# A change to a kernel

A Trainium2 kernel in raw Bass. Each change is traced through the code before it is run; then its result is given, and at the end why.

## The inputs

From the reference program:

~~~python
D_MODEL = 1024
BATCH = 1
SEQ = 256
DEPTH = 2
CHUNK = 64
Q_BLOCK = 128
LN_EPS = 1e-5
SB_HEADS = 8
SB_HEAD_DIM = 64
SB_WIDTH = SB_HEADS * SB_HEAD_DIM
RET_HEADS = 4
RET_HEAD_DIM = 128
RET_WIDTH = RET_HEADS * RET_HEAD_DIM
EVEN_IN = 3 * SB_WIDTH + 4 * RET_WIDTH
EVEN_MIX = SB_WIDTH + RET_WIDTH
DIFF_HEADS = 8
DIFF_HEAD_DIM = 64
DIFF_V_DIM = 2 * DIFF_HEAD_DIM
DIFF_QK = DIFF_HEADS * 2 * DIFF_HEAD_DIM
DIFF_VW = DIFF_HEADS * DIFF_V_DIM
ODD_IN = 2 * DIFF_QK + DIFF_VW
N_GROUPS = 4
EXPERTS_PER_GROUP = 8
N_EXPERTS = N_GROUPS * EXPERTS_PER_GROUP
TOP_K = 2
EXPERT_FF = 512
MOE_BLOCK = 128
N_EVEN = (DEPTH + 1) // 2
N_ODD = DEPTH // 2
GRID_W = 64
CTX_LEN = 256
N_MIXERS = 4
EPS = 1e-6
ROPE_THETA = 10000.0
NEG_INF = -1e30
HEAD_DIM = 64
D_FF = -(-(8 * D_MODEL) // (3 * 256)) * 256
SWA_HEADS = D_MODEL // HEAD_DIM
SWA_KV_HEADS = 4
SWA_WINDOW = 128
NA_HEADS = D_MODEL // HEAD_DIM
NA_KH = 8
NA_KW = 16
NA_QCB = 16
NA_SLAB = 2 * NA_KW
MLA_HEADS = 16
MLA_NOPE = 64
def setup_inputs(seed=0):
    out = dict(first_inputs(seed))
    for name, value in second_inputs(seed + 1).items():
        if name != "x":
            out[name + "_2"] = value
    return out
def setup_inputs(seed=0):
    import zlib
    import numpy as np
    out = dict(_drawn_inputs(seed))
    spreads = {}
    factors = {'b_ada': 2.813,
     'ret_gn_g': 8.0,
     'lambda_q1': 3.441,
     'lambda_k1': 5.108,
     'lambda_q2': 3.379,
     'lambda_k2': 4.735,
     'diff_subln_g': 8.0,
     'moe_b_group': 8.0,
     'moe_b_router': 5.877,
     'b_ada_2': 4.385,
     'g_mix_2': 8.0,
     'g_ffn_2': 2.67,
     'swa_g_q_2': 8.0,
     'swa_g_k_2': 8.0,
     'swa_sink_2': 8.0,
     'na_g_q_2': 8.0,
     'na_g_k_2': 8.0,
     'na_rpb_2': 8.0}
    for name, (base, spread) in spreads.items():
        noise = np.random.default_rng([zlib.crc32(name.encode()), seed]).standard_normal(out[name].shape)
        drawn = base * np.exp(spread * noise) if base else spread * noise
        out[name] = __import__('jax').numpy.asarray(drawn.astype(out[name].dtype))
    for name, factor in factors.items():
        out[name] = (out[name] * factor).astype(out[name].dtype)
    return out
~~~

## The kernel

This version passes the check below. Parts that the changes do not touch are left out, as marked.

~~~python
from contextlib import ExitStack
import numpy as np
import concourse.bass as bass
from concourse import mybir
F32 = mybir.dt.float32
I32 = mybir.dt.int32
ALU = mybir.AluOpType
ACT = mybir.ActivationFunctionType
AX_X = mybir.AxisListType.X
P = 128
D = 1024
KT = D // P
S = 256
# ... lines 14 to 16 left out
SB_HEADS, RET_HEADS, DIFF_HEADS = 8, 4, 8
# ... lines 18 to 161 left out
def build(nc, a, out):
    ctx = ExitStack()
    with ctx:
# ... lines 165 to 180 left out
        tiny = sb("tiny", [P, 96])
# ... lines 182 to 195 left out
        after = first[:, 1920:2048]
# ... lines 197 to 199 left out
        o1 = u[:, 1]
# ... lines 201 to 320 left out
        def job(name, tiles, sources=(), release=None):
            tile0[name] = state["t"]
            slot0[name] = len(loads)
            for _ in range(tiles):
                new_tile(state["x"][state["at"] % len(state["x"])])
                state["at"] += 1
            for i, src in enumerate(sources):
                by_tile = release is None or i == len(sources) - 1
                new_load(src, ("tile", state["t"] - 1) if by_tile else ("down", release + i + 1))
# ... lines 330 to 384 left out
                        ctx_tile("S", i)
# ... lines 386 to 388 left out
                        ctx_tile("T", i - 3)
# ... lines 390 to 426 left out
                new_load(v[L - 2, i].rearrange("p (k n) -> p k n", n=D), ("down", (L - 2) * TAIL + i + 1) if i < TAIL
                         else ("tile", state["t"] - 1))
                if L == 2 and 1 <= i < 7:
                    dot_jobs(3, 17 + i, 18 + i)
        job("spread0", 2)
        ada_jobs(0, 0, 2)
        dot_jobs(0, 4, 8)
        job("adafin0a", 1)
        job("even.0", 4, panel(a["even_w_in"][0], 0))
        dot_jobs(0, 8, 12)
        job("even.1", 4, panel(a["even_w_in"][0], 1))
        dot_jobs(0, 12, 16)
        job("sbS0", 4)
        job("even.2", 2, panel(a["even_w_in"][0], 2))
        dot_jobs(0, 16, 18)
        ada_jobs(2, 0, 1)
        job("sbR0", 4)
        job("even.3", 4, panel(a["even_w_in"][0], 3))
        dot_jobs(0, 18, 20)
        ada_jobs(2, 1, 2)
        job("sbO0", 2)
        job("sbS1", 4)
        job("even.4", 4, panel(a["even_w_in"][0], 4))
        dot_jobs(0, 20, 22)
        ada_jobs(2, 2, 3)
        job("sbR1", 4)
        job("even.5", 2, panel(a["even_w_in"][0], 5))
        dot_jobs(0, 22, 24)
        ada_jobs(2, 3, 4)
        job("sbO1", 2)
        job("retS", 4)
        job("even.6", 4, panel(a["even_w_in"][0], 6))
        job("adafin2a", 1)
        job("retO", 4)
        ada_jobs(2, 4, 6)
        job("retM", 2)
        ada_jobs(2, 6, 8)
        job("retV", 2)
        ada_jobs(2, 8, 10)
        ctx_jobs("even")
        ada_jobs(2, 10, 12)
        job("out0.0", 4, panel(a["even_w_out"][0], 0))
        job("adafin2b", 1)
        job("out0.1", 4, panel(a["even_w_out"][0], 1))
        x_banks(X_BANKS)
        ada_jobs(1, 0, 2)
        job("ln0a", 2)
        ada_jobs(1, 2, 4)
        job("adafin1a", 1)
        ctx_jobs("ln0a")
        job("route0", 1 + 4)
        ctx_jobs("route0a")
        job("route0c", 1)
        ctx_jobs("route0b")
        job("route0d", 2)
        expert_jobs(0)
        job("ln0b", 2)
        ctx_jobs("ln0b")
        x_banks(ALL_BANKS)
        for g in range(6):
            job(f"odd.{g}", 2 if g >= 4 else 4, panel(a["odd_w_in"][0], g))
            if g == 0:
                job("spread1", 2)
# ... lines 490 to 504 stand in the diff
            job(f"out1.{g}", 4, panel(a["odd_w_out"][0], g))
        job("adafin3a", 1)
        x_banks(X_BANKS)
        job("ln1a", 2)
        ctx_jobs("ln1a")
        job("route1", 1 + 4)
        ctx_jobs("route1a")
        job("route1c", 1)
        ctx_jobs("route1b")
        job("route1d", 2)
        expert_jobs(1)
        job("ln1b", 2)
        ctx_jobs("ln1b")
        for L in (2, 3):
            w_in = a["swa_w_qkv_2"][0] if L == 2 else a["na_w_qkv_2"][0]
            w_o = a["swa_w_o_2"][0] if L == 2 else a["na_w_o_2"][0]
            job(f"rms{L}a", 1)
            if L == 2:
                ctx_jobs("rms2a")
                assert not todo, todo
                x_banks(ALL_BANKS)
                steps2 = []
                for i in range(10):
                    steps2 += [("in", i)] + [("nrm", i - 1)] * (i >= 1) + [("rot", i - 2)] * (i >= 2)
                steps2 += [("v", 0), ("nrm", 9), ("rot", 8), ("v", 1), ("rot", 9)]
                cuts = [0, steps2.index(("in", 4)), steps2.index(("in", 8)), len(steps2)]
                panels2 = [steps2[cuts[g]:cuts[g + 1]] for g in range(3)]
                for g in range(3):
                    job(f"in2.{g}", len(panels2[g]), panel(w_in, g))
                tile2 = {e: tile0["in2.0"] + n for n, e in enumerate(steps2)}
                job("kswap", 1)
                job("spread2", 2)
            else:
                for g in range(6):
                    job(f"in3.{g}", 4 if g < 2 else 8 if g < 4 else 6, panel(w_in, g))
            for n in range(HQ + 5):
                if n < HQ:
                    job(f"aS{L}.{n}", 2)
                if n >= 6 and n % 2 == 0:
                    job(f"aO{L}.{(n - 6) // 2}", 1)
                if 2 <= n < HQ + 2:
                    job(f"aT{L}.{n - 2}", 2)
            for g in range(2):
                job(f"out{L}.{g}", 4, panel(w_o, g))
            job(f"rms{L}b", 1)
            for g in range(GU_PANELS):
                winograd_jobs(f"gu{L}.{g}", g, panel(a["w_gate_up_2"][L - 2], g))
                if L == 2 and g < 10:
                    dot_jobs(3, 8 + g, 9 + g)
            down_jobs(L)
        SEQ = [(2 * (n // 2) + d, n % 2) for n in range(HQ) for d in range(2)]
        SB0 = {2: DIFF_HEADS, 3: DIFF_HEADS + len(SEQ)}
        NB = {2: 0, 3: 10}
        RMS_N = {2: (5, 6), 3: (7, 8)}
        U_N = {2: (8, 16), 3: (24, 32)}
        MOD_N = {(0, 0): 1, (0, 1): 2, (2, 0): 3, (2, 1): 4, (1, 0): 5, (1, 1): 6, (3, 0): 7, (3, 1): 8}
        SUMMED = {(0, 0): (0, 8), (1, 0): (0, 16), (2, 0): (0, 16), (2, 1): (16, 48), (3, 0): (0, 16)}
        spread_in = [chid.rearrange("p a s -> p (a s)"), X(0, D), chid.rearrange("p a s -> p (a s)")]
        def NT(L, i):
            if L == 2:
                return tile2["nrm", i]
            if i < 8:
# ... lines 567 to 604 left out
        soft_r, soft_w = sem("reciprocals_ready"), sem("second_map_weighted")
        soft_z, soft_e, soft_p = sem("scores_shifted"), sem("exponentials_ready"), sem("probabilities_ready")
# ... lines 607 to 620 left out
        chain_v, chain_a = sem("dve_step"), sem("act_step")
# ... lines 622 to 642 left out
        def T(name, i=0):
            return tile0[name] + i
# ... lines 645 to 723 left out
        def _(pe):
# ... lines 725 to 864 left out
                            one_tile(ctile["S", i], lambda o: [
                                (o[:, S * b:S * b + S], cq[at, i // 2, P * b:P * b + P], keys) for b in range(2)])
                        if i % 2 and i >= 5:
                            pair = (i - 5) // 2
                            is_moved(pe, ctile["T", 2 * pair])
                            is_moved(pe, ctile["T", 2 * pair + 1])
# ... lines 871 to 877 left out
                            t = ctile["T", v]
# ... lines 879 to 922 left out
            def even():
# ... lines 924 to 964 left out
                sb_sums(0)
                project("even.3", rhs, S)
                ada(2, 1, 2)
                sb_values(0)
                sb_scores(1)
                project("even.4", rhs, S)
                ada(2, 2, 3)
                sb_sums(1)
                project_tokens("even.5", 1, 0, 512)
                ada(2, 3, 4)
                sb_values(1)
                for i in range(4):
                    is_moved(pe, T("even.3", i))
                    is_moved(pe, T("even.4", i))
                for h in range(4):
                    one_tile(T("retS", h), lambda o: [
                        (o[:, 0:256], rk[:, h, 0:P], rq[:, h]),
                        (o[:, 256:384], rk[:, h, P:S], rq[:, h, P:S])])
                project("even.6", rhs, S)
                ada_sums(2, "a")
                is_moved(pe, T("even.5", 0))
                is_moved(pe, T("even.5", 1))
                for h in range(4):
                    is_moved(pe, T("retS", h))
                    one_tile(T("retO", h), lambda o: [
                        (o[:, 0:256], rv[:, 0, P * h:P * h + P], ret_p[:, h, 0:256], True, False),
                        (o[:, 128:256], rv[:, 1, P * h:P * h + P], ret_p[:, h, 256:384], False, True)])
                ada(2, 4, 6)
                for h in range(2):
                    is_moved(pe, T("retO", 2 * h + 1))
                    is_moved(pe, T("retO", 2 * h))
                    one_tile(T("retM", h), lambda o: [(o[:, :], ones, ret_o[:, 2 * h:2 * h + 2])])
                ada(2, 6, 8)
                pe.wait_ge(ret_done, 1)
                for h in range(2):
                    one_tile(T("retV", h), lambda o: [(o[:, :], ones, ret_s[:, 2 * h:2 * h + 2])])
                ada(2, 8, 10)
                ctx("even")
                ada(2, 10, 12)
                pe.wait_ge(o_done, 1)
                is_moved(pe, T("sbO1", 1))
                is_moved(pe, T("sbO0", 1))
                is_moved(pe, T("sbO0", 0))
                is_moved(pe, T("sbO1", 0))
                for g in range(2):
                    project(f"out0.{g}", lambda k: o1[:, k], S)
                    if g == 0:
                        ada_sums(2, "b")
                ln_sums("ln0a", 1)
            def odd():
                rhs = modulated(2)
                for g in range(6):
                    if g >= 4:
                        project_tokens(f"odd.{g}", 1, 0, 512)
                    else:
                        project(f"odd.{g}", rhs, S)
                    if g == 0:
                        spread(1)
                pe.wait_ge(lam_p, 1)
                one_tile(T("lam"), lambda o: [(o[:, 0:2], ones, tiny[:, 0:2])])
                for i in range(4):
                    for g in range(4):
                        is_moved(pe, T(f"odd.{g}", i))
# ... lines 1028 to 1034 stand in the diff
                            for m in range(2):
                                at = slice(64 * m, 64 * m + 64)
                                q = dq[at, n, 0:P] if lo == 0 else dq[at, n, P:S]
                                r = mm(maps[m][:, lo:hi], q, dk[at, n, 0:hi - lo])
                                if lo:
# ... lines 1040 to 1047 stand in the diff
                        for c in range(3):
# ... lines 1049 to 1056 stand in the diff
                            (o[:, 128:256], dv[:, 1, P * h:P * h + P], daT[:, h % 2, 256:384], False, True)])
                for i in range(4):
                    pe.wait_ge(ret_done, 2 + i)
                    one_tile(T("dV", i), lambda o: [
                        (o[64 * j:64 * j + 64, 0:S], ones[:, 0:64], dsq[:, 2 * i + j]) for j in range(2)])
                waited = set()
                def broadcast(i):
                    pe.wait_ge(dr_done, i + 1)
                    for j in range(2):
                        one_tile(T("dB", 2 * i + j), lambda o: [
                            (o[:, 0:S], ones[64 * j:64 * j + 64, :], dr[64 * j:64 * j + 64, i])])
                def normed(k):
                    if k not in waited:
                        if k % 2 == 0 and k < 6:
                            broadcast(k // 2 + 1)
                        is_moved(pe, T("dB", k))
                        waited.add(k)
                    return o1[:, k]
                broadcast(0)
                for g in range(2):
                    project(f"out1.{g}", normed, S)
                ada_sums(3, "a")
                ln_sums("ln1a", 3)
            def routing(l):
                m = moe[l]
                ctx(f"ln{l}a")
                rhs = modulated(1 + 2 * l)
                pe.wait_ge(wroute_in, 32 * (l + 1))
                t = T(f"route{l}")
                b = open_tile(t)
                for tb in range(2):
                    for k in range(KT):
                        r = mm(b[:, 36 * tb:36 * tb + 36], rhs(k)[:, P * tb:P * tb + P],
                               wroute[:, 36 * k:36 * k + 36], k == 0, k == KT - 1)
                r.then_inc(filled[bank_of[t]], 1)
                for i in range(4):
                    t = T(f"route{l}", 1 + i)
                    b = open_tile(t)
                    for j in range(4):
                        n = 4 * i + j
                        r = pe.transpose(b[:, P * j:P * j + P], x[:, n % KT, P * (n // KT):P * (n // KT) + P], ident)
                    r.then_inc(filled[bank_of[t]], 1)
                ctx(f"route{l}a")
                pe.wait_ge(route_dve, 2 * l + 1)
                t = T(f"route{l}c")
                ch = route[:, R_CH:R_CH + 64]
                one_tile(t, lambda o: [
                    (o[:, 0:32], K("before"), ch[:, 0:32]),
                    (o[:, 32:64], K("before"), ch[:, 32:64], True, False),
                    (o[:, 32:64], ones, ch[:, 0:32], False, True),
                    (o[:, 64:96], ones, ch[:, 0:32], True, False),
                    (o[:, 64:96], ones, ch[:, 32:64], False, True)])
                ctx(f"route{l}b")
                pe.wait_ge(route_dve, 2 * l + 2)
                for i in range(2):
                    t = T(f"route{l}d", i)
                    b = open_tile(t)
                    for j in range(4):
                        v, tb = 2 * i + j // 2, j % 2
                        at = R_BC + P * (4 * i + j)
                        r = mm(b[:, P * j:P * j + P], route[:, at:at + P], ident)
                    r.then_inc(filled[bank_of[t]], 1)
            def experts(l):
# ... lines 1120 to 1205 left out
            def attention(L):
                for n in range(HQ + 5):
# ... lines 1208 to 1242 left out
                    if 2 <= n < HQ + 2:
                        v = n - 2
                        for d in range(2):
                            t = T(f"aT{L}.{v}", d)
                            z = zbuf[L][(2 * v + d) % 6]
                            pe.wait_ge(soft_p, SB0[L] + 2 * v + d + 1)
# ... lines 1249 to 1431 left out
        def _(act):
# ... lines 1433 to 1478 left out
            def copy_tile(t, o, width, func=ACT.Copy, **kw):
                is_filled(act, t)
                f(o, B(t)[:, 0:width], func, **kw).then_inc(moved[bank_of[t]], 1)
            def ctx(*point):
                for kind, i in points[point]:
# ... lines 1484 to 1499 left out
                    elif kind == "q":
                        copy_tile(ctile[kind, i], cq[:, i], S)
                    elif kind == "k":
                        copy_tile(ctile[kind, i], ck[:, i], S)
                    elif kind == "v":
                        copy_tile(ctile[kind, i], cv[:, i], S)
# ... lines 1506 to 1520 left out
                    elif kind == "swap":
                        copy_tile(ctile[kind, i], cks.rearrange("p a s -> p (a s)"), 512)
                    elif kind == "head":
                        if i < HQ:
                            table(LOGS)
                            act.wait_ge(c_z, i + 1)
                            sm = tiny[:, 16 + 16 * (i % 4):32 + 16 * (i % 4)]
                            t = ctile["S", i]
                            if i >= 4:
                                is_filled(act, ctile["T", i - 4])
                            elif i == 3:
                                is_filled(act, t)
                            for b in range(2):
                                r = f(cz[i % 4][:, S * b:S * b + S], B(t)[:, S * b:S * b + S], ACT.Exp,
                                      bias=sm[:, 4 + b:5 + b], accum_out=sm[:, 6 + b:7 + b])
                            r.then_inc(moved[bank_of[t]], 1)
                            f(sm[:, 8:10], sm[:, 4:6], ACT.Exp, bias=C("sink", i, 1)).then_inc(c_e, 1)
                        if 3 <= i < HQ + 3:
# ... lines 1539 to 1541 left out
                            copy_tile(ctile["T", v], cpT[:, v % 2].rearrange("p a s -> p (a s)"), 512)
                    elif kind == "gate":
# ... lines 1544 to 1546 left out
                        copy_tile(ctile[kind, i], chid[:, i % 4], S, ACT.Silu)
                    elif kind == "k3":
                        copy_tile(ctile[kind, i], nkc[:, i], S)
                        if i % 2:
                            p = i // 2
                            is_moved(act, ctile["k3", i - 1])
                            is_moved(act, ctile["k3", i])
                            if p >= 2:
                                is_filled(act, ctile["nrm3", p - 2])
                            f(cnsq(p), nkc[:, i - 1:i + 1], ACT.Square).then_inc(c_nsq3, 1)
                    elif kind == "nrm3":
                        if i >= 2:
                            act.wait_ge(c_nrm3, i - 1)
                        deviation(ctile[kind, i], crn(i), 512, 64, "eps_rms")
                    elif kind == "v3":
                        at = S * (i // 2)
                        copy_tile(ctile[kind, i], nvc[:, i % 2, at:at + S], S)
            def spread(n):
                for i in range(2):
                    copy_tile(T(f"spread{n}", i), spread_in[n][:, 512 * i:512 * i + 512], 512)
            def pad_heads(t, o0, o1_):
                is_filled(act, t)
                f(o0, B(t)[:, 0:S], ACT.Identity, scale=K("halfcol")[:, 0:1])
                f(o1_, B(t)[:, 0:S], ACT.Identity, scale=K("halfcol")[:, 1:2]).then_inc(moved[bank_of[t]], 1)
            def even():
                modulate(0, 0)
                act.dma_start(first, a["first"]).then_inc(first_in, 16)
                for i in range(4):
                    pad_heads(T("even.0", i), sq_pad[:, 2 * i], sq_pad[:, 2 * i + 1])
                scale_residual()
                for b in range(2):
                    table(LOGS)
                    act.wait_ge(sb_d, b + 1)
                    f(sb_l, sb_l, ACT.Exp).then_inc(chain_a, 1)
                    table(LOG)
                    act.wait_ge(chain_a, b + 1)
                    f(sb_l, sb_l, ACT.Ln, bias=K("one")).then_inc(sb_e, 1)
                    if b:
                        for i in range(4):
                            copy_tile(T("even.4", i), rk[:, i], S, scale=128 ** -0.5)
                    table(LOGS)
                    act.wait_ge(sb_a, b + 1)
                    f(sb_l, sb_z, ACT.Exp).then_inc(sb_w, 1)
                    if b:
                        for i in range(2):
                            copy_tile(T("even.5", i), rv[:, i], 512)
                    for i in range(2):
                        copy_tile(T(f"sbO{b}", i), o1[:, 2 * b + i], S)
                table(SILU)
                for i in range(4):
                    copy_tile(T("even.6", i), rg[:, i], S, ACT.Silu)
                for h in range(2):
                    inverse_root(T("retV", h), X(512 * h, 512), 512, P, "eps_ln")
                ctx("even")
                layer_norm("ln0a", 1, 0)
            def odd():
                modulate(1, 0)
                ctx("ln0b")
                for g in range(2):
                    for i in range(4):
                        t = 4 * g + i
                        copy_tile(T(f"odd.{g}", i), dq[:, t], S, scale=0.125 / slope(t))
                    if g == 0:
                        spread(1)
                scale_residual()
                for i in range(2):
# ... lines 1613 to 1622 stand in the diff
                                z = dz3[n % 3][:, m, lo:hi]
                                r = f(z, z, ACT.Exp, scale=slope(n), bias=sm[:, 4 + c:5 + c],
                                      accum_out=sm[:, 8 + c:9 + c])
# ... lines 1626 to 1644 stand in the diff
            def experts(l):
                m = moe[l]
                modulate(l, 1)
                ctx(f"ln{l}a")
                for i in range(2):
                    copy_tile(T(f"route{l}", 1 + i), xnat[:, 0, 512 * i:512 * i + 512], 512)
                ctx(f"route{l}a")
                table(LOGS)
                act.wait_ge(route_dve, 2 * l + 1)
                f(route[:, R_EXP:R_EXP + 10], route[:, R_EXP:R_EXP + 10], ACT.Exp).then_inc(route_act, 1)
                is_filled(act, T(f"route{l}", 4))
                scale_residual()
                ctx(f"route{l}b")
                for i in range(2):
                    copy_tile(T(f"route{l}d", i), drow[:, 2 * i:2 * i + 2], 512)
                def one_pass(i, ctx):
                    act.wait_ge(m["gathered"], 2 * i + 1)
                    for k in range(4):
                        f(xg[:, k], bank[0][:, P * k:P * k + P], ACT.Identity, scale=mod[:, l, 32 + k, 0:1],
                          bias=mod[:, l, 24 + k, 0:1]).then_inc(m["xg_by_act"], 1)
                    ctx("g")
                    ctx(0)
                    table(SILU)
                    act.wait_ge(m["phase"], 6 * i + 2)
                    f(sil, bank[2][:, :], ACT.Silu).then_inc(m["silu"], 1)
                    ctx(1)
                    ctx(2)
                    ctx(3)
                    act.wait_ge(m["turned"], i + 1)
                    f(hidT.rearrange("p a b -> p (a b)"), bank[4][:, :], ACT.Copy).then_inc(m["turned_out"], 1)
                    ctx("t")
                    ctx(4)
                    act.wait_ge(m["phase"], 6 * i + 6)
                    f(ysb[:, 0:512], bank[4][:, :], ACT.Copy).then_inc(m["y_by_act"], 1)
                    ctx(5)
                    ctx("s")
                for i in range(PASSES[l]):
                    one_pass(i, lambda at: ctx(l, i, at))
                table(SILU)
                act.wait_ge(info_done, 2 * l + 2)
                n = act.value_load(info[0:1, 0:1], min_val=1, max_val=MAX_GROUPS)
                with act.Fori(0, n) as i:
                    one_pass(i + PASSES[l], lambda at: None)
                layer_norm(f"ln{l}b", 2, l)
                if l:
                    ctx("ln1b")
            def rms(L, half, name):
                if half == 0 and L == 2:
                    act.wait_ge(x_act, 4 * KT)
                sqv = W(0, KT, S)
                table(LOGS)
                for k in range(KT):
                    if half == 1:
                        is_moved(act, T(f"out{L}.{k // 4}", k % 4))
                    elif L == 3:
                        act.wait_ge(x_done, k + 1)
                    f(sqv[:, k], x[:, k], ACT.Square).then_inc(sq_act, 1)
                inverse_root(T(name), X(0, S), S, D, "eps_rms")
                act.wait_ge(mod_done, MOD_N[L, half])
                for k in range(KT):
                    cnt["cent"] += 1
                    act.wait_ge(cent_done, cnt["cent"])
                    f(u[:, 0, k], u[:, 0, k], ACT.Identity, bias=mod[:, L, 24 * half + k, 0:1]).then_inc(u_act, 1)
            def head_norms(L):
# ... lines 1709 to 1721 left out
                if L == 2:
                    for kind, i in steps2:
                        if kind == "in":
                            copy_tile(tile2["in", i], wq[:, i] if i < 8 else kx[:, i - 8], S)
# ... lines 1726 to 1732 left out
                for i in range(16):
                    if i + 1 < 16:
                        square(i + 1)
                    if i in (8, 10):
                        v = (i - 8) // 2
                        copy_tile(IT(4, v), nv[:, v, 0:512], 512)
# ... lines 1739 to 1741 left out
            def attention(L):
                def exps(q):
                    h, qb = SEQ[q]
                    act.wait_ge(soft_z, SB0[L] + q + 1)
                    sm = tiny[:, 16 + 16 * (q % 4):32 + 16 * (q % 4)]
                    z = zbuf[L][q % 6]
                    if L == 2:
                        f(sm[:, 8:9], C("sink", h, 1), ACT.Exp, bias=sm[:, 4:5])
                    f(z, z, ACT.Exp, bias=sm[:, 4:5], accum_out=sm[:, 6:7]).then_inc(soft_e, 1)
                def turned(q):
# ... lines 1752 to 1754 left out
                    copy_tile(T(f"aT{L}.{q // 2}", q % 2), pT[:, h % 4, :, P * qb:P * qb + P], 512)
# ... lines 1756 to 1792 left out
            def second(L):
                rms(L, 0, f"rms{L}a")
                if L == 2:
                    ctx("rms2a")
                    head_norms(2)
                    copy_tile(T("kswap"), kxs.rearrange("p a s -> p (a s)"), 512)
                    spread(2)
                else:
                    for i in range(8):
                        copy_tile(T(f"in3.{i // 4}", i % 4), nq[:, i], S)
# ... lines 1803 to 1826 left out
        def _(dve):
# ... lines 1828 to 1855 left out
            def spread(n, at):
                step(tt(spread_in[n].rearrange("p (k m) -> p k m", m=P), ident.unsqueeze(1).broadcast_to([P, KT, P]),
                        cond[:, at:at + KT].unsqueeze(2).broadcast_to([P, KT, P]), ALU.mult))
                dve.tensor_copy(tiny[:, 90:91], tiny[:, 91:92]).then_inc(spread_done, 1)
# ... lines 1860 to 1895 left out
            def copy_tile(t, o, width):
                is_filled(dve, t)
                dve.tensor_copy(o, B(t)[:, 0:width]).then_inc(moved[bank_of[t]], 1)
            def ctx(*point):
                for kind, i in points[point]:
# ... lines 1901 to 1906 left out
                    elif kind == "nrm":
                        p = NORM_PAIRS[i]
                        invert(ctile[kind, i], crn(i))
                        g = tiny[:, 8:9] if p < 4 else C("swa_gk")
                        stt(cpair(p), cpair(p), g, crn(i), ALU.mult, ALU.mult).then_inc(c_nrm, 1)
                    elif kind == "head":
                        if i >= 6 and i % 2 == 0:
                            pair = (i - 6) // 2
                            copy_tile(ctile["O", pair], uc[:, pair], S)
                        if 2 <= i < HQ + 2:
                            v = i - 2
                            sm = tiny[:, 16 + 16 * (v % 4):32 + 16 * (v % 4)]
                            z = cz[v % 4]
                            dve.wait_ge(c_e, v + 1)
                            step(tt(sm[:, 10:12], sm[:, 6:8], sm[:, 8:10], ALU.add))
                            step(dve.reciprocal(sm[:, 12:14], sm[:, 10:12]))
                            for b in range(2):
                                r = ts(z[:, S * b:S * b + S], z[:, S * b:S * b + S], sm[:, 12 + b:13 + b], None, ALU.mult)
                            r.then_inc(c_p, 1)
                        if i < HQ:
                            t = ctile["S", i]
                            sm = tiny[:, 16 + 16 * (i % 4):32 + 16 * (i % 4)]
                            is_filled(dve, t)
                            step(dve.tensor_reduce(sm[:, 0:2], B(t)[:, :].rearrange("p (b k) -> p b k", b=2), AX_X,
                                                   ALU.max))
                            ts(sm[:, 4:6], sm[:, 0:2], C("sink", i, 1), -1.0, ALU.max, ALU.mult).then_inc(c_z, 1)
# ... lines 1933 to 1955 left out
            def layer_norm(name, which, L):
# ... lines 1957 to 1964 left out
                dve.tensor_copy(tiny[:, 90:91], tiny[:, 91:92]).then_inc(moved[bank_of[t]], 1)
# ... lines 1966 to 1989 left out
            def even():
                dve.memset(tiny[:, :], 0.0).then_inc(chain_v, 1)
# ... lines 1992 to 2007 left out
                step(ts(tiny[:, 8:9], C("swa_gq"), 0.125, None, ALU.mult))
                step(ts(tiny[:, 9:10], C("na_gq"), 0.125, None, ALU.mult))
# ... lines 2010 to 2026 left out
                def sb_exponents(b):
# ... lines 2028 to 2033 left out
                    dve.tensor_copy(tiny[:, 90:91], tiny[:, 91:92]).then_inc(sb_a, 1)
                dots(0, 8, 12)
                for i in range(4):
                    copy_tile(T("even.1", i), sk[:, i], S)
# ... lines 2038 to 2042 left out
                for i in range(2):
                    copy_tile(T("even.2", i), sv[:, i], 512)
# ... lines 2045 to 2047 left out
                dots(0, 18, 20)
                for i in range(4):
                    copy_tile(T("even.3", i), rq[:, i], S)
                ada(2, 1, 2)
                sb_distances(1)
                dots(0, 20, 21)
                sb_softplus(1)
                dots(0, 21, 22)
                ada(2, 2, 3)
                sb_exponents(1)
                dots(0, 22, 24)
                dots_ready(0, "b")
                ada(2, 3, 4)
                dve.wait_ge(first_in, 16)
                for h in range(4):
                    t = T("retS", h)
                    is_filled(dve, t)
                    tt(ret_p[:, h], B(t)[:, 0:384], decay[:, h], ALU.mult).then_inc(moved[bank_of[t]], 1)
                ada_sums(2, "a")
                is_filled(dve, T("sbO1", 1))
                for h in range(4):
                    copy_tile(T("retO", h), ret_o[:, h], S)
                ada(2, 4, 6)
                for h in range(2):
                    t = T("retM", h)
                    is_filled(dve, t)
                    v = ret_o[:, 2 * h:2 * h + 2]
                    stt(v, B(t)[:, :].rearrange("p (a s) -> p a s", a=2), -1.0 / P, v, ALU.mult,
                        ALU.add).then_inc(moved[bank_of[t]], 1)
                    is_moved(dve, t)
                    r = tt(ret_s[:, 2 * h:2 * h + 2], v, v, ALU.mult)
                r.then_inc(ret_done, 1)
                ada(2, 6, 8)
                for h in range(2):
                    root_ready(T("retV", h))
                step(tt(ret_o, ret_o, X(0, 4, S), ALU.mult))
                for h in range(4):
                    is_moved(dve, T("even.6", h))
                    r = stt(o1[:, 4 + h], ret_o[:, h], C("ret_g", h, 1), rg[:, h], ALU.mult, ALU.mult)
                r.then_inc(o_done, 1)
                ada(2, 8, 10)
                ctx("even")
                ada(2, 10, 12)
                add_mixer(0)
                layer_norm("ln0a", 1, 0)
            def odd():
                modulate(1, 0)
                ctx("ln0b")
                tt(tiny[:, 0:2], C("lam", 0, 2), C("lam", 2, 2), ALU.mult).then_inc(lam_p, 1)
                ts(tiny[:, 6:7], C("subln"), (1.0 - LAMBDA_INIT) / 64, None, ALU.mult)
                spread(1, 0)
                spread_ready(1)
                dots(1, 8, 14)
                for g in (2, 3):
                    for i in range(4):
                        copy_tile(T(f"odd.{g}", i), dk[:, 4 * (g - 2) + i], S)
                    dots(1, 14 + 5 * (g - 2), 19 + 5 * (g - 2))
                dots_ready(1, "b")
                for i in range(2):
                    copy_tile(T("odd.5", i), dv[:, i, 512:1024], 512)
                is_moved(dve, T("lam"))
                dve.wait_ge(dist_in, 16)
                step(tt(tiny[:, 4:5], tiny[:, 3:4], tiny[:, 2:3], ALU.subtract))
# ... lines 2111 to 2117 stand in the diff
                            for qb, (lo, hi) in enumerate(((0, 128), (128, 384))):
                                c = 2 * m + qb
                                r = dve.tensor_tensor_reduce(
                                    out=dz3[n % 3][:, m, lo:hi], in0=B(t)[:, lo:hi], in1=dist[:, lo:hi], scale=1.0,
                                    scalar=-3e38, op0=ALU.subtract, op1=ALU.max, accum_out=sm[:, c:c + 1])
                            r.then_inc(moved[bank_of[t]], 1)
                        is_moved(dve, T(f"dS{n}", 0))
# ... lines 2125 to 2141 stand in the diff
                        r.then_inc(soft_p, 1)
                for i in range(4):
                    pair = o1[:, 2 * i:2 * i + 2]
                    is_moved(dve, T(f"dO{2 * i}"))
                    is_moved(dve, T(f"dO{2 * i + 1}"))
                    tt(dsq[:, 2 * i:2 * i + 2], pair, pair, ALU.mult).then_inc(ret_done, 1)
                for k in range(8):
                    t = T("dB", k)
                    is_filled(dve, t)
                    stt(o1[:, k], o1[:, k], tiny[:, 6:7], B(t)[:, 0:S], ALU.mult,
                        ALU.mult).then_inc(moved[bank_of[t]], 1)
                add_mixer(1)
                ada_sums(3, "a")
                layer_norm("ln1a", 1, 1)
            def routing(l):
                ctx(f"ln{l}a")
                if l == 0:
                    ada_sums(1, "a")
                at = {"n": R_SMALL}
                def new(*dims):
                    n = int(np.prod(dims))
                    v = route[:, at["n"]:at["n"] + n]
                    at["n"] += n
                    assert at["n"] <= 2048
                    if len(dims) == 1:
                        return v
                    names = "abcd"[:len(dims)]
                    return v.rearrange(f"p ({' '.join(names)}) -> p {' '.join(names)}", **dict(zip(names, dims)))
                def wide(v, n):
                    return v.unsqueeze(2).broadcast_to([P, 2, n])
                def first_of(v, top, n, out_index, eq):
                    step(tt(eq, v, wide(top, n), ALU.is_equal))
                    step(stt(eq, eq, -1000.0, iota_of(n), ALU.mult, ALU.add))
                    step(dve.tensor_reduce(out_index, eq, AX_X, ALU.min))
                    step(ts(out_index, out_index, 1000.0, None, ALU.add))
                def iota_of(n):
                    return K("iota")[:, 0:n].unsqueeze(1).broadcast_to([P, 2, n])
                t = T(f"route{l}")
                is_filled(dve, t)
                lg = new(2, 36)
                logits = B(t)[:, 0:72].rearrange("p (a b) -> p a b", a=2)
                bias = C("b_route", 36 * l, 36).unsqueeze(1).broadcast_to([P, 2, 36])
                tt(lg, logits, bias, ALU.add).then_inc(moved[bank_of[t]], 1)
                is_moved(dve, t)
                gl = lg[:, :, 0:4]
                gmax, grp, eq4, g1h = new(2), new(2), new(2, 4), new(2, 4)
                step(dve.tensor_reduce(gmax, gl, AX_X, ALU.max))
                ex = route[:, R_EXP:R_EXP + 10].rearrange("p (a b) -> p a b", a=2)
                tt(ex[:, :, 0:4], gl, wide(gmax, 4), ALU.subtract)
                first_of(gl, gmax, 4, grp, eq4)
                step(tt(g1h, iota_of(4), wide(grp, 4), ALU.is_equal))
                pick, ing, eq8 = new(2, 4, 8), new(2, 8), new(2, 8)
                for tb in range(2):
                    r = tt(pick[:, tb], lg[:, tb, 4:36].rearrange("p (g e) -> p g e", g=4),
                           g1h[:, tb].unsqueeze(2).broadcast_to([P, 4, 8]), ALU.mult)
                step(r)
                for tb in range(2):
                    r = dve.tensor_reduce(ing[:, tb], pick[:, tb].rearrange("p g e -> p e g"), AX_X, ALU.add)
                step(r)
                top, idx, rest = new(2, 2), new(2, 2), new(2, 8)
                step(dve.tensor_reduce(top[:, 0], ing, AX_X, ALU.max))
                first_of(ing, top[:, 0], 8, idx[:, 0], eq8)
                step(tt(eq8, iota_of(8), wide(idx[:, 0], 8), ALU.is_equal))
# ... lines 2205 to 2216 left out
                for i in range(2):
                    copy_tile(T(f"route{l}", 3 + i), xnat[:, 1, 512 * i:512 * i + 512], 512)
# ... lines 2219 to 2376 left out
            def head_norms(L):
# ... lines 2378 to 2385 left out
                if L == 2:
                    dve.wait_ge(rope_in, 16)
                    for kind, i in steps2:
                        if kind == "nrm":
# ... lines 2390 to 2392 left out
                            g = tiny[:, 8:9] if i < 8 else C("swa_gk")
# ... lines 2394 to 2396 left out
                        elif kind == "v":
                            copy_tile(tile2["v", i], wv[:, i], S)
                    return
                for i in range(16):
                    if i < 8:
                        copy_tile(IT(2 + i // 4, i % 4), nk[:, i], S)
                    if i in (12, 14):
                        v = (i - 12) // 2
                        copy_tile(IT(5, v), nv[:, v, 512:1024], 512)
                    r = X(2048 + 512 * (i % 2), S)
                    invert(NT(L, i), r)
                    v, g = (nq[:, i], tiny[:, 9:10]) if i < 8 else (nk[:, i - 8], C("na_gk"))
                    stt(v, v, g, r, ALU.mult, ALU.mult).then_inc(nrm_q, 1)
            def attention(L):
                def scalars(n):
                    return tiny[:, 16 + 32 * (n % 2):48 + 32 * (n % 2)].rearrange("p (d c) -> p d c", d=2)
                def shift(n):
                    h, qb = 2 * (n // 2), n % 2
                    sm = scalars(n)
                    for d in range(2):
# ... lines 2417 to 2422 left out
                        r = dve.tensor_tensor_reduce(
# ... lines 2424 to 2426 left out
                            accum_out=sm[:, d, 1:2])
# ... lines 2428 to 2430 left out
                    ts(sm[:, :, 4], sm[:, :, 1], -1.0, None, ALU.mult).then_inc(soft_z, 2)
                def norm(n):
                    sm = scalars(n)
                    dve.wait_ge(soft_e, SB0[L] + 2 * n + 2)
                    if L == 2:
                        step(tt(sm[:, :, 10], sm[:, :, 6], sm[:, :, 8], ALU.add))
                    step(dve.reciprocal(sm[:, :, 11], sm[:, :, 10 if L == 2 else 6]))
                    for d in range(2):
                        z = zbuf[L][(2 * n + d) % 6]
                        ts(z, z, sm[:, d, 11:12], None, ALU.mult).then_inc(soft_p, 1)
# ... lines 2441 to 2448 left out
                for n in range(HQ + 5):
# ... lines 2450 to 2455 left out
                    if n >= 6 and n % 2 == 0:
                        pair = (n - 6) // 2
                        copy_tile(T(f"aO{L}.{pair}"), u[:, 0, pair], S)
# ... lines 2459 to 2493 left out
            def ffn(L):
# ... lines 2495 to 2587 left out
                for c, name in enumerate(("p4", "p4b")):
# ... lines 2589 to 2592 left out
                    dve.tensor_copy(tiny[:, 92 + c:93 + c], tiny[:, 91:92]).then_inc(moved[bank_of[t]], 1)
# ... lines 2594 to 2704 left out
~~~

## The check

Each version is built for the chip and then run in the instruction-level simulator with its race detector on. The run must end, and the outputs must be finite and agree with the reference within bounds. A version can fail by a data race, a semaphore race, a deadlock, NaN or inf, wrong values, a read of memory that it has not written, or a refusal by the build. The simulator fills memory that was never written with NaN and refuses most reads of bytes that still belong to an earlier tile.

## Change 1, to the kernel above

~~~diff
--- before.py
+++ after.py
@@ -490,15 +490,15 @@
             if g < 4:
                 dot_jobs(1, 8 + 4 * g, 12 + 4 * g)
         job("lam", 1)
-        for n in range(DIFF_HEADS + 3):
+        for n in range(DIFF_HEADS + 4):
             if n < DIFF_HEADS:
                 job(f"dS{n}", 2)
             if n % 2 and n < 8:
                 ada_jobs(3, n // 2, n // 2 + 1)
-            if 2 <= n < DIFF_HEADS + 2:
-                job(f"dT{n - 2}", 1)
-            if n >= 3:
-                job(f"dO{n - 3}", 1)
+            if 3 <= n < DIFF_HEADS + 3:
+                job(f"dT{n - 3}", 1)
+            if n >= 4:
+                job(f"dO{n - 4}", 1)
         job("dV", 4)
         job("dB", 8)
         for g in range(2):
@@ -1028,7 +1028,7 @@
                 for g in (4, 5):
                     for i in range(2):
                         is_moved(pe, T(f"odd.{g}", i))
-                for n in range(DIFF_HEADS + 3):
+                for n in range(DIFF_HEADS + 4):
                     if n < DIFF_HEADS:
                         maps = [open_tile(T(f"dS{n}", m)) for m in range(2)]
                         for lo, hi in ((0, 128), (128, 384)):
@@ -1040,8 +1040,8 @@
                                     r.then_inc(filled[bank_of[T(f"dS{n}", m)]], 1)
                     if n % 2 and n < 8:
                         ada(3, n // 2, n // 2 + 1)
-                    if 2 <= n < DIFF_HEADS + 2:
-                        h = n - 2
+                    if 3 <= n < DIFF_HEADS + 3:
+                        h = n - 3
                         pe.wait_ge(soft_p, h + 1)
                         t = T(f"dT{h}")
                         o = open_tile(t)
@@ -1049,8 +1049,8 @@
                             src = (0, 128, 256)[c]
                             r = pe.transpose(o[:, src:src + P], da[:, h % 2, src:src + P], ident)
                         r.then_inc(filled[bank_of[t]], 1)
-                    if n >= 3:
-                        h = n - 3
+                    if n >= 4:
+                        h = n - 4
                         is_moved(pe, T(f"dT{h}"))
                         one_tile(T(f"dO{h}"), lambda o: [
                             (o[:, 0:256], dv[:, 0, P * h:P * h + P], daT[:, h % 2, 0:256], True, False),
@@ -1613,10 +1613,10 @@
                     copy_tile(T("odd.4", i), dv[:, i, 0:512], 512)
                 table(LOGS)
                 copy_tile(T("lam"), tiny[:, 2:4], 2, ACT.Exp)
-                for n in range(DIFF_HEADS + 4):
+                for n in range(DIFF_HEADS + 5):
                     if n < DIFF_HEADS:
                         act.wait_ge(soft_z, n + 1)
-                        sm = tiny[:, 16 + 16 * (n % 2):32 + 16 * (n % 2)]
+                        sm = tiny[:, 16 + 16 * (n % 3):32 + 16 * (n % 3)]
                         for m in range(2):
                             for qb, (lo, hi) in enumerate(((0, 128), (128, 384))):
                                 c = 2 * m + qb
@@ -1626,19 +1626,19 @@
                         r.then_inc(soft_e, 1)
                     if 1 <= n <= DIFF_HEADS:
                         h = n - 1
-                        sm = tiny[:, 16 + 16 * (h % 2):32 + 16 * (h % 2)]
+                        sm = tiny[:, 16 + 16 * (h % 3):32 + 16 * (h % 3)]
                         act.wait_ge(soft_r, n)
                         for qb, (lo, hi) in enumerate(((0, 128), (128, 384))):
                             z = dz3[h % 3][:, 1, lo:hi]
                             r = f(z, z, ACT.Copy, scale=sm[:, 14 + qb:15 + qb])
                         r.then_inc(soft_w, 1)
-                    if 2 <= n < DIFF_HEADS + 2:
-                        h = n - 2
+                    if 3 <= n < DIFF_HEADS + 3:
+                        h = n - 3
                         if h >= 2:
                             is_filled(act, T(f"dO{h - 2}"))
                         copy_tile(T(f"dT{h}"), daT[:, h % 2], 384)
-                    if n >= 4:
-                        copy_tile(T(f"dO{n - 4}"), o1[:, n - 4], S)
+                    if n >= 5:
+                        copy_tile(T(f"dO{n - 5}"), o1[:, n - 5], S)
                 for i in range(4):
                     inverse_root(T("dV", i), dr[:, i], S, P, "eps_ln", dr_done)
                 layer_norm("ln1a", 1, 1)
@@ -2111,7 +2111,9 @@
                 step(ts(tiny[:, 5:6], tiny[:, 4:5], -LAMBDA_INIT, None, ALU.add))
                 for n in range(DIFF_HEADS + 2):
                     if n < DIFF_HEADS:
-                        sm = tiny[:, 16 + 16 * (n % 2):32 + 16 * (n % 2)]
+                        sm = tiny[:, 16 + 16 * (n % 3):32 + 16 * (n % 3)]
+                        if n >= 3:
+                            dve.wait_ge(soft_p, n - 2)
                         for m in range(2):
                             t = T(f"dS{n}", m)
                             is_filled(dve, t)
@@ -2125,17 +2127,18 @@
                         is_moved(dve, T(f"dS{n}", 1))
                         ts(sm[:, 4:8], sm[:, 0:4], -slope(n), None, ALU.mult).then_inc(soft_z, 1)
                     if 1 <= n <= DIFF_HEADS:
-                        h = n - 1
-                        sm = tiny[:, 16 + 16 * (h % 2):32 + 16 * (h % 2)]
+                        sm = tiny[:, 16 + 16 * ((n - 1) % 3):32 + 16 * ((n - 1) % 3)]
                         dve.wait_ge(soft_e, n)
                         step(dve.reciprocal(sm[:, 12:16], sm[:, 8:12]))
                         ts(sm[:, 14:16], sm[:, 14:16], tiny[:, 5:6], None, ALU.mult).then_inc(soft_r, 1)
                     if n % 2 and n < 8:
                         ada(3, n // 2, n // 2 + 1)
-                    if 1 <= n <= DIFF_HEADS:
+                    if n >= 2:
+                        h = n - 2
+                        sm = tiny[:, 16 + 16 * (h % 3):32 + 16 * (h % 3)]
                         if h >= 2:
                             is_filled(dve, T(f"dT{h - 2}"))
-                        dve.wait_ge(soft_w, n)
+                        dve.wait_ge(soft_w, h + 1)
                         for qb, (lo, hi) in enumerate(((0, 128), (128, 384))):
                             r = stt(da[:, h % 2, lo:hi], dz3[h % 3][:, 0, lo:hi], sm[:, 12 + qb:13 + qb],
                                     dz3[h % 3][:, 1, lo:hi], ALU.mult, ALU.add)
~~~

### Trace

1. The hunks in order.
 - Job list: the loop runs to `DIFF_HEADS + 4` (n = 0..11), with `dT{n-3}` at 3 <= n < 11 and `dO{n-4}` at n >= 4. This alters tile numbering and the PSUM bank assignment.
 - PE: the same bounds. It touches `soft_p`, `da[:, h % 2]`, `daT[:, h % 2]` and the `filled` counts.
 - ACT: n = 0..12, `sm` slots modulo 3, `dT` copy at h = n-3, `dO` copy at n-5.
 - DVE: `sm` modulo 3, a new `dve.wait_ge(soft_p, n - 2)` from n = 3, and the combine moved to h = n-2 with `wait_ge(soft_w, h + 1)`.

2. Tile order. PE opens `dS n` (2 tiles), then `ada` on odd n < 8, then `dT{n-3}`, then `dO{n-4}`. The jobs list gives the same sequence. n=0: dS0. n=3: dS3, ada(1,2), dT0. n=4: dS4, dT1, dO0. n=10: dT7, dO6. n=11: dO7. Eight `dT` and eight `dO` appear in both lists, so no tile is created without a fill.

3. ACT trips. `dT` is copied at n = 3..10 (h = 0..7) and `dO` at n = 5..12 (index 0..7). All sixteen tiles are moved, as `dV`'s `is_moved(dve, T(f"dO{2 * i}"))` and the bank successors need.

4. DVE trips over n = 0..9. Scores run at n = 0..7, the reciprocal for head n-1 at n = 1..8, and the combine for head n-2 at n = 2..9. The old loop already ran to 9, with that trip empty, so head 7 is now combined at n = 9. `h` is no longer assigned in the reciprocal block, but that block spells out `(n - 1) % 3`, and `h` is set under `if n >= 2` before its next use. Names hold.

5. Reuse of `dz3[n % 3]`: can head n's scores overwrite head n-3 while it is still in use? For n = 3, the combine of head 0 reads `dz3[0]` at DVE n = 2 and its last instruction increments `soft_p` to 1. The new wait is `soft_p >= 1`. ACT's last write to that slot is the Copy for head 0, which increments `soft_w`, and the combine waited for `soft_w >= 1`. At n = 7 the wait is 5: heads 0..4 are combined and head 4 is the previous owner of slot 1. Both engines are closed by that wait.

6. Reuse of the scalars. Slots are 16:32, 32:48 and 48:64, inside the 96 columns. Head n writes columns 0:4, then 4:8; ACT writes 8:12; DVE writes 12:16 one trip later; ACT reads 14:16 and the combine reads 12:14. Would modulo 2 have collided? At n = 2 the reads of head 0's 12:14 come after head 2's first writes, and head 2's own 12:16 come only at n = 3. With three slots the question is moot: head 3's writes to slot 0 follow the same `soft_p` wait. The indices agree at every site: DVE scores `n % 3`, ACT exp `n % 3`, ACT weight `h % 3` with h = n-1, DVE reciprocal `(n-1) % 3`, combine `h % 3`.

7. Is 12:16 visible to its readers? `step(dve.reciprocal(...))` completes before the `ts` on 14:16, whose increment of `soft_r` is awaited by ACT (`act.wait_ge(soft_r, n)`, head n-1). The combine of that head waits on `soft_w`, which follows `soft_r`. Ordered.

8. Columns 48:64 are newly used here. Printed users, after the opening `memset` of all of `tiny`, are the context heads (16 + 16*(i%4)) and the second attention. For a completed context head, DVE waited on `c_e`, which follows ACT's reads of those scalars. A context head left half finished when `odd()` starts would lose its slot 2. The point assignment is left out, so this stays an unproved risk. Later, attention(2) and later context heads start on DVE after the combine waited on `soft_w`, which comes after ACT's last read of 48:64.

9. `da[:, h % 2]`. The combine of h waits `is_filled(dve, dT{h-2})`, so PE has finished transposing the previous owner. PE's `pe.wait_ge(soft_p, h + 1)` with h = n-3 matches the one increment per head. For h = 0, the wait at PE n = 3 is for 1, produced at DVE n = 2.

10. `daT[:, h % 2]`. ACT's copy of `dT{h}` waits `is_filled(act, dO{h-2})`, and PE's `dO{h}` waits `is_moved(pe, dT{h})`. At n = 5 ACT writes daT[0] for h = 2 after dO0, filled at PE n = 4. Closed.

11. Does the stagger make a cycle? PE n needs `soft_p = n-2` from DVE n-1. DVE n-1 needs its own scores (PE n-1), `soft_e` of head n-2 (ACT n-2), `soft_w` of head n-3 (ACT n-2), and dT{n-5} (PE n-2). ACT n-2 needs soft_z and soft_r from DVE n-2, dT{n-5} from PE n-2 and dO{n-7} from PE n-3. PE n also needs dT{n-4} moved, by ACT n-1, which needs DVE n-1 and PE n-1. Nothing points forward.

12. Bank reuse. The bank list and the tile count of one `ada` job are left out; eight banks and one tile serve as a trial. At n = 6, the tile eight before `dT{n-3}` is then `dO{n-6}`, moved at ACT n-1, whose needs are met by PE n-1. There `dS n` second tile meets `dT{n-5}`, moved at ACT n-2. There `dO{n-4}` meets a dS{n-1} tile, moved at DVE n-1. With more `ada` tiles the predecessor tends to be an earlier one in the same or previous trip, whose mover does not depend on the tile being opened. No loop appears.

13. The new wait itself: DVE waits for `soft_p`, which only DVE raises, in the preceding trip. At n = 3 the count is already due from n = 2, so it cannot block for ever. Cumulative counts stay 8 for each of the diff semaphores, which agrees with `SB0[2] = DIFF_HEADS`.

14. Arithmetic. The combine still forms z0 * r0 + z1, with z1 already weighted by -λ-type column 14:16. Head 7 at n = 9 uses slot 1 in both `sm` and `dz3`. PE's `dV` follows `ret_done`, raised after all `dO` are moved. Values are unchanged and every operand kind was already in use.

15. Weighing. The riskiest new access is the score write of head n into `dz3[n % 3]` and its scalar slot, one trip after head n-3 is combined; `dve.wait_ge(soft_p, n - 2)` closes it. What remains open is an unseen user of `tiny[:, 48:64]` live across the odd layer. The forecast is that the version passes.

Verdict before the run: it passes the check (chance of passing: 84 in 100).

### Result

The version passed the check. It also gave the right result on a Trainium2 chip.

## Why change 1 passed

A near version failed with a data race:

~~~text
RaceCondition: Single-core race (core 0)
WRITE(tiny) without proper synchronization with prior op READ(tiny) which is DVE instruction #866, but this WRITE is only synchronized with DVE instructions through #863.
[cut]
~~~

From that version to this one:

~~~diff
--- before.py
+++ after.py
@@ -1617,5 +1617,5 @@
                     if n < DIFF_HEADS:
                         act.wait_ge(soft_z, n + 1)
-                        sm = tiny[:, 16 + 16 * (n % 2):32 + 16 * (n % 2)]
+                        sm = tiny[:, 16 + 16 * (n % 3):32 + 16 * (n % 3)]
                         for m in range(2):
                             for qb, (lo, hi) in enumerate(((0, 128), (128, 384))):
@@ -1627,5 +1627,5 @@
                     if 1 <= n <= DIFF_HEADS:
                         h = n - 1
-                        sm = tiny[:, 16 + 16 * (h % 2):32 + 16 * (h % 2)]
+                        sm = tiny[:, 16 + 16 * (h % 3):32 + 16 * (h % 3)]
                         act.wait_ge(soft_r, n)
                         for qb, (lo, hi) in enumerate(((0, 128), (128, 384))):
@@ -2112,5 +2112,5 @@
                 for n in range(DIFF_HEADS + 2):
                     if n < DIFF_HEADS:
-                        sm = tiny[:, 16 + 16 * (n % 2):32 + 16 * (n % 2)]
+                        sm = tiny[:, 16 + 16 * (n % 3):32 + 16 * (n % 3)]
                         if n >= 3:
                             dve.wait_ge(soft_p, n - 2)
@@ -2128,5 +2128,5 @@
                         ts(sm[:, 4:8], sm[:, 0:4], -slope(n), None, ALU.mult).then_inc(soft_z, 1)
                     if 1 <= n <= DIFF_HEADS:
-                        sm = tiny[:, 16 + 16 * ((n - 1) % 2):32 + 16 * ((n - 1) % 2)]
+                        sm = tiny[:, 16 + 16 * ((n - 1) % 3):32 + 16 * ((n - 1) % 3)]
                         dve.wait_ge(soft_e, n)
                         step(dve.reciprocal(sm[:, 12:16], sm[:, 8:12]))
@@ -2136,5 +2136,5 @@
                     if n >= 2:
                         h = n - 2
-                        sm = tiny[:, 16 + 16 * (h % 2):32 + 16 * (h % 2)]
+                        sm = tiny[:, 16 + 16 * (h % 3):32 + 16 * (h % 3)]
                         if h >= 2:
                             is_filled(dve, T(f"dT{h - 2}"))
~~~

The risk is reuse of the scalar slots in `tiny`, because the combine of head n-2 now reads columns 12:14 in DVE trip n, after that trip's `soft_z` increment. Before the change it ran a trip earlier, ahead of that increment.

The line that keeps it right is `sm = tiny[:, 16 + 16 * (h % 3):32 + 16 * (h % 3)]`, with the same modulo at every site. Head n then reuses head n-3's slot, and `dve.wait_ge(soft_p, n - 2)` covers that slot's last reader.

The near version kept `% 2`. The message names neither the writer nor the columns; of two pairs that share the slot, only the second shares columns:
- ACT's Exp for head n (first n = 2), released by `soft_z`, writes 8:12 of the slot whose 12:14 the later combine reads. Ids fit if waits are uncounted: `ts` #863, reciprocal, `ts`, combine #866. The columns differ, so this needs a coarser check than exact columns.
- In trip 8 the reciprocal of head 7 overwrites 12:16, of which head 5's combine reads 12:14 in trip 7. Here `ada(3, 3, 4)`, whose body is left out, stands between the `soft_z` increment and that combine, so the ids cannot be matched. The `soft_p` wait stands under `n < DIFF_HEADS`, so trip 8 lacks it.

Three slots remove the second: in trip 8 the previous owner is head 4, covered by trip 7's wait for 5. The rule, a write ordered after the slot's earlier reads, comes from the message.

The trace in hindsight. The forecast was right. One remark in step 14 is false, without effect on the verdict: `ret_done` is raised once per pair of `dO` tiles, and `dV` tile i waits for `2 + i`, so it follows only the moves of pairs 0 to i and not of all `dO`. Steps 5 and 6 decide it: head n's slot belonged to head n-3, and the `soft_p` wait covers its combine. Step 6 asked whether modulo 2 would collide, then called it moot. It compared only DVE's own writes up to n = 3, and missed trip 8, where the new wait is absent. It therefore never said why the third slot is necessary. Step 8 rested on left-out context assignments; the run settles its doubt about 48:64 for this program. Step 12 guessed eight banks and one `ada` tile; the pass settles that no deadlock occurs, not the guess.

To carry over. When a consumer is moved one trip later, past the semaphore increment that releases another engine, recount the slots of every buffer it reads, small scalars included. Check the trips after the last one in which a guarded wait still runs.
